# A change to a kernel

A Trainium2 kernel in Tile. Each change is traced through the code before it is run; then its result is given, and at the end why.

## The inputs

From the reference program:

~~~python
D_MODEL = 1024
BATCH = 1
SEQ = 512
DEPTH = 1
GRID_W = 64
CTX_LEN = 256
D_MIX = D_MODEL
D_POOL = D_MIX // 2
POOL_WINDOWS = (2, 4, 8, 16)
POOL_GW = D_POOL // len(POOL_WINDOWS)
D_ATTN = D_MIX - D_POOL
NA_HEADS = 8
NA_HEAD_DIM = D_ATTN // NA_HEADS
NA_KH_MAX = 8
NA_KW = 16
D_IN = D_POOL + 3 * D_ATTN
PEER_HEADS = 8
PEER_NKEYS = 128
PEER_N_EXPERTS = PEER_NKEYS * PEER_NKEYS
PEER_TOPK = 16
PEER_DKEY = 256
PEER_TOKEN_BLOCK = 128
N_MOD = 6
EPS = 1e-6
kernel_name = 'hybrid_pool_natten_peer_dit_layer'
_drawn_inputs = setup_inputs
def setup_inputs(seed: int = 0) -> dict:
    key = jax.random.key(seed)
    ks = jax.random.split(key, 18)
    f32 = jnp.float32
    D = D_MODEL
    def nrm(k, shape, s):
        return jax.random.normal(k, shape, f32) * s
    return {
        'x': nrm(ks[0], (BATCH, SEQ, D), 1.0),
        'c': nrm(ks[1], (BATCH, D), 1.0),
        'ctx': nrm(ks[2], (BATCH, CTX_LEN, D), 1.0),
        'c_ctx': nrm(ks[3], (D,), 1.0),
        'ada_w': nrm(ks[4], (DEPTH, D, N_MOD * D), 0.5 * D ** -0.5),
        'ada_b': nrm(ks[5], (DEPTH, N_MOD * D), 0.01),
        'norm1_g': 1.0 + nrm(ks[6], (DEPTH, D), 0.05),
        'w_in': nrm(ks[7], (DEPTH, D, D_IN), D ** -0.5),
        'pool_w': nrm(ks[8], (DEPTH, len(POOL_WINDOWS), POOL_GW, POOL_GW), POOL_GW ** -0.5),
        'pool_scale': 1.0 + nrm(ks[9], (DEPTH, D_POOL), 0.1),
        'na_rpb': nrm(ks[10], (DEPTH, NA_HEADS, 2 * NA_KH_MAX - 1, 2 * NA_KW - 1), 0.2),
        'w_out': nrm(ks[11], (DEPTH, D_MIX, D), D_MIX ** -0.5),
        'norm2_g': 1.0 + nrm(ks[12], (DEPTH, D), 0.05),
        'peer_wq': nrm(ks[13], (DEPTH, D, PEER_HEADS * PEER_DKEY), D ** -0.5),
        'peer_keys': nrm(ks[14], (DEPTH, PEER_HEADS, 2, PEER_NKEYS, PEER_DKEY // 2), (PEER_DKEY // 2) ** -0.5),
        'peer_u': nrm(ks[15], (DEPTH, PEER_N_EXPERTS, D), D ** -0.5),
        'peer_v': nrm(ks[16], (DEPTH, PEER_N_EXPERTS, D), 0.5),
        'final_g': 1.0 + nrm(ks[17], (D,), 0.05),
    }
def setup_inputs(seed=0):
    import zlib
    import numpy as np
    out = dict(_drawn_inputs(seed))
    spreads = {}
    factors = {'ctx': 2.667, 'ada_b': 4.277, 'norm1_g': 4.156, 'na_rpb': 8.0, 'norm2_g': 2.827}
    for name, (base, spread) in spreads.items():
        noise = np.random.default_rng([zlib.crc32(name.encode()), seed]).standard_normal(out[name].shape)
        drawn = base * np.exp(spread * noise) if base else spread * noise
        out[name] = jnp.asarray(drawn.astype(out[name].dtype))
    for name, factor in factors.items():
        out[name] = (out[name] * factor).astype(out[name].dtype)
    return out
~~~

## The kernel

This version passes the check below. Parts that the changes do not touch are left out, as marked.

~~~python
from contextlib import ExitStack
import concourse.bass as bass
import concourse.tile as tile
from concourse import mybir
F32 = mybir.dt.float32
F32R = mybir.dt.float32r
BF = mybir.dt.bfloat16
F16 = mybir.dt.float16
I32 = mybir.dt.int32
U32 = mybir.dt.uint32
AF = mybir.ActivationFunctionType
OP = mybir.AluOpType
AX = mybir.AxisListType
P = 128
D = 1024
KC = D // P
SEQ = 512
CTX = 256
H = 8
NK = 128
TOPK = 16
EPS = 1e-6
NEG = -1e30
TD = 384
NAHEAD = 48
AH0 = 24
AH1 = 1
GF, GA = 2, 1
GX = 5
ORDER = (0, 1, 4, 5, 6, 7, 2, 3)
BGS, BGO, BGQ = 3, 2, 3
TW = 32
NTB = TD // TW
TB = 16
GSCALE = 32768.0
WCH = 4
SIZES = [16 // (a + 1) for a in range(16)]
STARTS = [sum(SIZES[:a]) for a in range(16)]
NCAND = sum(SIZES)
WINDOWS = (2, 4, 8, 16)
def build(tc, A, out, taps=None):
    nc = tc.nc
    es = ExitStack()
    with es:
        _build(tc, nc, es, A, out, taps or {})
def _build(tc, nc, es, A, out, taps):
    PS = bass.MemoryType.PSUM
    persist = es.enter_context(tc.tile_pool(name="persist", bufs=1))
    stream = es.enter_context(tc.tile_pool(name="stream", bufs=1))
    dram = es.enter_context(tc.tile_pool(name="dram", bufs=1, space=bass.MemoryType.DRAM))
    ps1 = es.enter_context(tc.tile_pool(name="ps1", bufs=2, space=PS))
    def tap(name, ap):
        if name in taps:
            nc.sync.dma_start(taps[name], ap)
    act = nc.scalar.activation
    def mm3(o, lh, ll, rh, rl, start, stop):
        nc.tensor.matmul(o, lh, rh, start=start, stop=False)
        nc.tensor.matmul(o, lh, rl, start=False, stop=False)
        nc.tensor.matmul(o, ll, rh, start=False, stop=stop)
    def source(n):
        if n < -4:
            return A["w_in"][ORDER[n + 12]]
        if n < 0:
            return A["w_out"][n + 4]
        return A["wq"][n] if n < 8 else A["u4"][n - 8]
    NSRC = 8 + NK // 2
    raws, parts = {}, {}
    def ld(n):
        if n < NSRC:
            raws[n] = stream.tile([P, KC, 256], F32, tag="raw", name="raw", bufs=3)
            nc.sync.dma_start(raws[n], source(n))
    def sp_hi(n):
        if n < NSRC:
            hi = stream.tile([P, KC, 256], F32R, tag="whi", name="whi", bufs=2)
            act(hi, raws[n], AF.Copy)
            parts[n] = [hi, None]
    def sp_lo(n):
        if n < NSRC:
            lo = stream.tile([P, KC, 256], F32R, tag="wlo", name="wlo", bufs=2)
            nc.vector.tensor_sub(lo, raws.pop(n), parts[n][0].bitcast(F32))
            parts[n][1] = lo
    def advance(n):
        sp_hi(n + 1)
        sp_lo(n + 1)
        ld(n + 4)
    small = persist.tile([P, 276], F32, name="small")
    nc.sync.dma_start(small, A["small"])
    g1T, g2T, psc, adab = small[:, 0:8], small[:, 8:16], small[:, 16:20], small[:, 20:68]
    edge, ccr, identf = small[:, 68:132], small[:, 132:148], small[:, 148:276]
    mhalf = persist.tile([P, 8], F32, name="mhalf")
    nc.vector.memset(mhalf, -0.5)
    xq = [persist.tile([P, D], F32, name=f"xq{t}") for t in range(4)]
    modT = persist.tile([P, 48, 2], F32, name="modT")
    front = ExitStack()
    fp = front.enter_context(tc.tile_pool(name="front", bufs=1))
    psf = front.enter_context(tc.tile_pool(name="psf", bufs=2, space=PS))
    g2_dram = dram.tile([1, D], F32, name="g2_dram")
    g1row = persist.tile([P, D], F32, tag="row", name="g1row")
    a2 = persist.tile([P, KC], F32, name="a2")
    cc = persist.tile([P, KC, 2], F32, name="cc")
    ccf = cc.rearrange("p k c -> p (k c)")
    et = fp.tile([P, 16], F32, name="et")
# ... lines 103 to 106 left out
    ones = persist.tile([P, P], F32, name="ones")
    nc.vector.memset(ones, 1.0)
    def ada_gen(chunks, stage, new_acc):
        seq = [(c, k) for c in chunks for k in range(KC)]
        got = {}
        def fetch(i):
            if i < len(seq):
                c, k = seq[i]
                got[i] = stage()
                nc.sync.dma_start(got[i], A["ada"][c, k // 2, :, k % 2, :])
        for i in range(3):
            fetch(i)
        for i, (c, k) in enumerate(seq):
            row = c in (2, 5)
            if k == 0:
                acc = [new_acc() for _ in range(2)]
                if row:
                    for n in range(2):
                        nc.vector.memset(acc[n], 0.0)
                        nc.sync.dma_start(acc[n][0:1, :], A["ada_b"][c:c + 1, n * 512:(n + 1) * 512])
                    yield 1
            for n in range(2):
                w = got[i][:, n * 512:(n + 1) * 512]
                if k == 0 and not row:
                    nc.vector.tensor_scalar(acc[n], w, cc[:, k, 0:1], None, op0=OP.mult)
                else:
                    nc.vector.scalar_tensor_tensor(acc[n], w, cc[:, k, 0:1], acc[n], op0=OP.mult, op1=OP.add)
                if n == 1:
                    got.pop(i)
                    fetch(i + 3)
                yield 1
            if k < KC - 1:
                continue
            if row:
                for n in range(2):
                    hs = slice(n * 512, (n + 1) * 512)
                    pt = ps1.tile([P, 512], F32, tag="p1", name="prow")
                    if c == 2:
                        nc.tensor.matmul(pt, ones, acc[n], start=True, stop=True)
                        act(g1row[:, hs], pt, AF.Copy)
                    else:
                        nc.tensor.matmul(pt[0:1, :], ones[:, 0:1], acc[n], start=True, stop=True)
                        act(acc[n][0:1, :], pt[0:1, :], AF.Copy)
                        nc.sync.dma_start(g2_dram[:, hs], acc[n][0:1, :])
                    yield 1
            else:
                pt = ps1.tile([P, 512], F32, tag="p1", name="pcol")
                for m in range(KC):
                    nc.tensor.matmul(pt[:, m:m + 1], acc[m // 4][:, (m % 4) * P:(m % 4 + 1) * P], ones[:, 0:1],
                                     start=True, stop=True)
                nc.vector.tensor_add(modT[:, 8 * c:8 * c + 8, 0], pt[:, 0:8], adab[:, 8 * c:8 * c + 8])
                if c == 4:
                    nc.vector.scalar_tensor_tensor(a2, modT[:, 32:40, 0], 1.0, g2T, op0=OP.add, op1=OP.mult)
                yield 1
    back = []
    def bg(n):
        while n > 0 and back:
            if next(back[0], 0) == 0:
                back.pop(0)
            else:
                n -= 1
    def flush():
        bg(1 << 20)
    ws = {}
    cxt = []
    def ld_x(t):
        nc.sync.dma_start(xq[t], A["x"][t * P:(t + 1) * P, :])
    def ld_c(t):
        c_ = fp.tile([P, D], F32, tag="KS", name="cx", bufs=4)
        nc.sync.dma_start(c_, A["ctx"][t * P:(t + 1) * P, :])
        cxt.append(c_)
    VNA = fp.tile([P, 6, 512], F32, name="vn")
    VN = [VNA[:, t, :] for t in range(6)]
    XR = [fp.tile([P, 2, SEQ], F32, tag="QH", name="xr", bufs=4) for _ in range(4)]
    hhi = persist.tile([P, KC, SEQ], F32R, tag="hhi", name="hhi")
    hlo = persist.tile([P, KC, SEQ], F32R, tag="hlo", name="hlo")
# ... lines 183 to 187 left out
    for c, kp in ((0, 0), (1, 0), (0, 1), (1, 1), (0, 2), (0, 3), (1, 2)):
        if c == 0:
            ws[c, kp] = stream.tile([P, 2, D], F32, tag="wlo" if kp % 2 else "whi", name="aw0", bufs=2)
        else:
            ws[c, kp] = stream.tile([P, 2, D], F32, tag="raw", name="aw1", bufs=3)
        nc.sync.dma_start(ws[c, kp], A["ada"][c, kp])
    def rstd_of(x, pool):
        st = pool.tile([P, 2], F32, tag="st", name="st", bufs=4)
        scr = pool.tile([P, D], BF, tag="pool", name="sq", bufs=3)
        act(scr, x, AF.Square, accum_out=st[:, 0:1])
        nc.vector.tensor_scalar(st[:, 1:2], st[:, 0:1], 1.0 / D, EPS, op0=OP.mult, op1=OP.add)
        nc.gpsimd.tensor_tensor(st[:, 0:1], st[:, 1:2], mhalf[:, 0:1], op=OP.pow)
        return st[:, 0:1]
    def edges(t):
        return t.rearrange("p (a c) -> p a c", c=64)[:, ::7, :]
    def diag(tiles):
        dg = fp.tile([P, 4, P], F32, tag="pr", name="dg", bufs=3)
        rs = [rstd_of(x, fp) for x in tiles]
        for t, r in enumerate(rs):
            nc.vector.tensor_scalar(dg[:, t, :], identf, r, None, op0=OP.mult)
        return dg
    def raw_T(tiles, dg, raw_of, runs, ks):
        for k in ks:
            pt = psf.tile([P, 512], F32, tag="TOS"[k % 3], name="pT")
            for t, x in enumerate(tiles):
                nc.tensor.matmul(pt[:, t * P:(t + 1) * P], x[:, k * P:(k + 1) * P], dg[:, t, :], start=True, stop=True)
            for dst, src in runs:
                if len(tiles) == 4:
                    act(dst(raw_of(k)), src(pt), AF.Copy)
                else:
                    nc.vector.tensor_copy(dst(raw_of(k)), src(pt))
    def modulate(k, raw_of, e, hi, lo):
        r = raw_of(k)
        act(r, r, AF.Identity, bias=modT[:, k, e:e + 1], scale=am1[:, k, e:e + 1])
        nc.vector.tensor_copy(hi[:, k, :], r)
        nc.vector.tensor_sub(lo[:, k, :], r, hi[:, k, :].bitcast(F32))
    craw = VNA[:, 0:4, :].rearrange("p a (b c) -> p (a b) c", c=CTX)
    c_of = lambda k: craw[:, k, :]
    x_of = lambda k: XR[k // 2][:, k % 2, :]
    xruns = [(lambda t: t[:, 64:448], lambda p: p[:, 0:384]),
             (edges, lambda p: p[:, 384:512].rearrange("p (a c) -> p a c", c=64))]
    dgc = diag(cxt)
    raw_T(cxt, dgc, c_of, [(lambda t: t, lambda p: p[:, :CTX])], range(KC))
    dgx = diag(xq)
    acc0 = fp.tile([P, 2, D], F32, tag="m8", name="aacc2", bufs=2)
    pts = [ps1.tile([P, 512], F32, tag="p1", name="pada") for _ in range(2)]
    def ada0(kp, e):
        for j in range(2):
            k = 2 * kp + j
            if k == 0:
                nc.vector.tensor_scalar(acc0[:, e, :], ws[0, kp][:, j, :], cc[:, k, e:e + 1], None, op0=OP.mult)
            else:
                nc.vector.scalar_tensor_tensor(acc0[:, e, :], ws[0, kp][:, j, :], cc[:, k, e:e + 1], acc0[:, e, :],
                                               op0=OP.mult, op1=OP.add)
    def ada1(kp):
        for j in range(2):
            k = 2 * kp + j
            for n in range(2):
                nc.tensor.matmul(pts[n][0:2, :], cc[:, k, :], ws[1, kp][:, j, n * 512:(n + 1) * 512],
                                 start=k == 0, stop=k == KC - 1)
    def mod_col(e):
        pt = psf.tile([P, 512], F32, tag="TO"[e], name="pcol2")
        for k in range(KC):
            nc.tensor.matmul(pt[:, k:k + 1], acc0[:, e, k * P:(k + 1) * P], ones[:, 0:1], start=True, stop=True)
        return lambda: nc.vector.tensor_add(modT[:, 0:8, e], pt[:, 0:8], adab[:, 0:8])
    raw_T(xq, dgx, x_of, xruns, range(0, 4))
    ada0(0, 0)
    ada0(0, 1)
    ada1(0)
    ld(-12)
    ws[1, 3] = fp.tile([P, 2, D], F32, tag="m8", name="aw1", bufs=2)
    for e in range(2):
        nc.sync.dma_start(ws[1, 3][:, e, :], A["ada"][1, 3][:, e, :])
    raw_T(xq, dgx, x_of, xruns, range(4, 6))
    ada0(1, 0)
    ada0(1, 1)
    ada1(1)
    ld(-11)
    raw_T(xq, dgx, x_of, xruns, range(6, 8))
    for kp in (2, 3):
        ada0(kp, 0)
        ada0(kp, 1)
    ada1(2)
    sp_hi(-12)
    sp_lo(-12)
    ld(-10)
    ld(-9)
    ada1(3)
    mod_col(0)()
    rows = [fp.tile([2, 512], F32, tag="pr", name="arow", bufs=3) for _ in range(2)]
    pt = psf.tile([P, 512], F32, tag="O", name="pada2")
    act(rows[0], pts[0][0:2, :], AF.Copy)
    nc.vector.tensor_copy(rows[1], pts[1][0:2, :])
    for k in range(KC):
# ... lines 282 to 284 left out
    am1 = fp.tile([P, KC, 2], F32, name="am1")
# ... lines 286 to 288 left out
    chi = fp.tile([P, KC, CTX], F32R, tag="m8", name="chi", bufs=2)
    clo = fp.tile([P, KC, CTX], F32R, tag="m8", name="clo", bufs=2)
    KS, QH, QL = [], [], []
    halves = (slice(0, 64), slice(64, 128))
    def k_parts(jj, cs, p):
        for e in range(2):
            r, o = halves[e], halves[1 - e]
            act(KS[jj][r, e, cs], p[r, :], AF.Copy)
            nc.vector.tensor_sub(KS[jj][o, e, cs], p[r, :], KS[jj][r, e, cs].bitcast(F32))
    def q_parts(jj, p):
        if jj % 2 == 0:
            QL.append(fp.tile([P, 4, SEQ], F32R, tag="m8", name="ql", bufs=2))
        QH.append(fp.tile([P, 2, SEQ], F32R, tag="QH", name="qh", bufs=4))
        ql = QL[jj // 2][:, (jj % 2) * 2:(jj % 2) * 2 + 2, :]
        for e in range(2):
            r, o = halves[e], halves[1 - e]
            for d, s in ((lambda z: z[:, 0:384], lambda z: z[:, 64:448]),
                         (lambda z: z[:, 384:512].rearrange("p (a c) -> p a c", c=64), edges)):
                act(d(QH[jj][r, e, :]), s(p[r, :]), AF.Copy, scale=0.125)
                nc.vector.scalar_tensor_tensor(d(ql[r, e, :]), s(p[r, :]), 0.125, d(QH[jj][r, e, :]).bitcast(F32),
                                               op0=OP.mult, op1=OP.subtract)
                yield 1
            act(QH[jj][o, e, :], QH[jj][r, e, :].bitcast(F32), AF.Copy)
            nc.vector.tensor_copy(ql[o, e, :], ql[r, e, :].bitcast(F32))
            yield 1
    def run(gen):
        for _ in gen:
            pass
    xps = []
    def pooling(g, x):
        w = WINDOWS[g]
        pw = fp.tile([P, P], F32, tag="pw", name="pw", bufs=2)
        nc.sync.dma_start(pw, A["pool_w"][g])
        s = fp.tile([P, 528], F32, tag="pool", name="pl", bufs=3)
        nc.vector.tensor_add(s[:, 1:528], x[:, 0:527], x[:, 1:528])
        yield 1
        lo_, hi_ = 1, 528
        step = 1
        while step * 2 < w:
            s2 = fp.tile([P, 528], F32, tag="pool", name="pl", bufs=3)
            a, b = lo_ + step, hi_ - step
            nc.vector.tensor_add(s2[:, a:b], s[:, a - step:b - step], s[:, a + step:b + step])
            s, lo_, hi_, step = s2, a, b, step * 2
            yield 1
        hw = w // 2
        nc.vector.tensor_mul(s[:, 8:8 + hw], s[:, 8:8 + hw], edge[:, g * 16:g * 16 + hw])
        nc.vector.tensor_mul(s[:, 520 - hw:520], s[:, 520 - hw:520], edge[:, g * 16 + 8:g * 16 + 8 + hw])
        po = fp.tile([P, 512], F32, tag="pool", name="po", bufs=3)
        sv = s[:, 8:520].rearrange("p (r c) -> p c r", c=64)
        xv = x[:, 8:520].rearrange("p (r c) -> p c r", c=64)
        pv = po.rearrange("p (c r) -> p c r", r=8)
        for d0, s0, n in ((0, 8, 48), (48, 0, 8), (56, 56, 8)):
            nc.vector.scalar_tensor_tensor(pv[:, d0:d0 + n, :], sv[:, s0:s0 + n, :], 1.0 / w, xv[:, s0:s0 + n, :],
                                           op0=OP.mult, op1=OP.subtract)
            if d0 == 0:
                yield 1
        yield 1
        pt = ps1.tile([P, 512], F32, tag="p1", name="pp")
        nc.tensor.matmul(pt, pw, po, start=True, stop=True)
        act(x[:, 0:512], pt, AF.Copy, scale=psc[:, g:g + 1])
        yield 1
    def mm_cols(pt, n, j, ks=range(KC), ctx=False):
        whi, wlo = parts[n]
        cs = slice(j * P, (j + 1) * P)
        sh, sl = (chi, clo) if ctx else (hhi, hlo)
        for k in ks:
            mm3(pt, whi[:, k, cs], wlo[:, k, cs], sh[:, k, :], sl[:, k, :], k == 0, k == KC - 1)
    def pz(tag="S"):
        return psf.tile([P, 512], F32, tag=tag, name="pz")
    def pool_in(jj, pt):
        xp = fp.tile([P, 528], F32, tag="xp", name="xp", bufs=4)
        nc.vector.memset(xp[:, 0:8], 0.0)
        nc.vector.memset(xp[:, 520:528], 0.0)
        act(xp[:, 8:520].rearrange("p (r c) -> p r c", c=64), pt.rearrange("p (c r) -> p r c", r=8), AF.Copy)
        xps.append(xp)
        back.append(pooling(jj, xp))
    first = [pz(), pz()]
    for k in range(KC):
        modulate(k, x_of, 0, hhi, hlo)
        for j in range(2):
            mm_cols(first[j], -12, j, [k])
    mod1()
    sp_hi(-11)
    for j in range(2):
        pool_in(j, first[j])
    sp_lo(-11)
    ld(-8)
    for k in range(KC):
        modulate(k, c_of, 1, chi, clo)
    back.insert(0, ada_gen((2, 3), lambda: fp.tile([P, D], F32, tag="QH", name="adk", bufs=4),
                           lambda: fp.tile([P, 512], F32, tag="pr", name="aacc", bufs=3)))
    for i in range(1, 7):
        n = i - 12
        sec, half = divmod(ORDER[i], 2)
        if sec == 1:
            flush()
        groups = []
        if sec == 3:
            for t in range(6):
                def mm_v(pt, t=t):
                    sh, sl = (hhi, hlo) if t < 4 else (chi, clo)
                    c0 = (t if t < 4 else t - 4) * P
                    for k in range(KC):
                        mm3(pt[:, :256], sh[:, k, c0:c0 + P], sl[:, k, c0:c0 + P], parts[n][0][:, k, :],
                            parts[n][1][:, k, :], k == 0, k == KC - 1)
                groups.append((mm_v, lambda pt, t=t: act(VN[t][:, half * 256:half * 256 + 256], pt[:, :256], AF.Copy)))
        else:
            for j in range(2):
                jj = half * 2 + j
                if sec == 2:
                    KS.append(fp.tile([P, 2, SEQ + CTX], F32R, tag="KS", name="ks", bufs=4))
                evac = {0: lambda pt, jj=jj: pool_in(jj, pt), 1: lambda pt, jj=jj: run(q_parts(jj, pt)),
                        2: lambda pt, jj=jj: k_parts(jj, slice(0, SEQ), pt)}[sec]
                groups.append((lambda pt, j=j: mm_cols(pt, n, j), evac))
                if sec == 2:
                    groups.append((lambda pt, j=j: mm_cols(pt[:, :CTX], n, j, ctx=True),
                                   lambda pt, jj=jj: k_parts(jj, slice(SEQ, SEQ + CTX), pt[:, :CTX])))
        for x, (mm, evac) in enumerate(groups):
            pt = pz()
            mm(pt)
            if x == 0:
                advance(n)
            evac(pt)
            bg(BGS)
    mixh = persist.tile([P, KC, SEQ], F32R, tag="hhi", name="mixh")
    mixl = persist.tile([P, KC, SEQ], F32R, tag="hlo", name="mixl")
    btile = []
    for i in range(2):
        b = fp.tile([P, 3, 256], F32, name=f"bt{i}")
        nc.vector.memset(b[:, 1, :], 0.0)
        btile.append(b)
    bts = {}
    def scores(h, b):
        j, e = divmod(h, 2)
        ks, bs = KS[j][:, e, :], slice(b * P, (b + 1) * P)
        qh, ql = QH[j][:, e, bs], QL[j // 2][:, (j % 2) * 2 + e, bs]
        if b == 0:
            bts[h] = btile[h % 2]
            nc.sync.dma_start(bts[h][:, ::2, :], A["bias"][h].rearrange("b p n -> p b n"))
        bt = bts[h]
        sp = psf.tile([P, 512], F32, tag="S", name="ps")
        kc = ks[:, SEQ:SEQ + CTX]
        if b < 3:
            pieces, kb = [(sp[:, 0:256], ks[:, b * P:b * P + 256]), (sp[:, 256:512], kc)], [b, b + 1, 4, 5]
        else:
            ends = ks[:, :SEQ].rearrange("p (a n) -> p a n", n=P)[:, ::3, :]
            pieces, kb = [(sp[:, 0:256], kc), (sp[:, 256:512].rearrange("p (a n) -> p a n", n=P), ends)], [4, 5, 0, 3]
        for o, kk in pieces:
            nc.tensor.matmul(o, qh, kk, start=True, stop=False)
            nc.tensor.matmul(o, ql, kk, start=False, stop=True)
        pr = fp.tile([P, 512], F32, tag="pr", name="pr", bufs=3)
        st = fp.tile([P, 4], F32, tag="ast", name="ast", bufs=6)
        bias_ap = bt[:, b // 3:b // 3 + 2, :].rearrange("p a n -> p (a n)")
        nc.vector.tensor_tensor_reduce(pr, sp, bias_ap, op0=OP.add, op1=OP.min, scale=-1.0,
                                       scalar=3.0e38, accum_out=st[:, 0:1])
        act(pr, pr, AF.Exp, scale=-1.0, bias=st[:, 0:1], accum_out=st[:, 2:3])
        return h, b, pr, kb, st
    def norm(h, b, pr, kb, st):
        nc.vector.reciprocal(st[:, 3:4], st[:, 2:3])
        nc.vector.tensor_scalar(pr, pr, st[:, 3:4], None, op0=OP.mult)
        return h, b, pr, kb
    def turn(h, b, pr, kb):
        tp = psf.tile([P, 512], F32, tag="T", name="tp")
        for j in range(4):
            nc.tensor.transpose(tp[:, j * P:(j + 1) * P], pr[:, j * P:(j + 1) * P], identf)
        pT = fp.tile([P, 528], F32, tag="pool", name="pT", bufs=3)[:, :512]
        act(pT, tp, AF.Copy)
        return h, b, pT, kb
    ops = {}
    def values(h, b, pT, kb):
        if h % 2 == 0 and b == 0:
            ops[h // 2] = psf.tile([P, 512], F32, tag="O", name="op")
        op = ops[h // 2]
        e = (h % 2) * 64
        for j in range(4):
            nc.tensor.matmul(op[e:e + 64, b * P:(b + 1) * P], VN[kb[j]][:, h * 64:(h + 1) * 64],
                             pT[:, j * P:(j + 1) * P], start=j == 0, stop=j == 3)
        if h % 2 == 1 and b == 3:
            k = 4 + h // 2
            act(mixh[:, k, :], op, AF.Copy)
            nc.vector.tensor_sub(mixl[:, k, :], op, mixh[:, k, :].bitcast(F32))
    A_, B_, C_ = {}, {}, {}
    def att_scores(n):
        A_[n] = scores(n // 4, n % 4)
    def att_norm(n):
        if n in A_:
            B_[n] = norm(*A_.pop(n))
    def pool_out():
        for g in range(4):
            act(mixh[:, g, :], xps[g][:, 0:512], AF.Copy)
            yield 1
            nc.vector.tensor_sub(mixl[:, g, :], xps[g][:, 0:512], mixh[:, g, :].bitcast(F32))
            yield 1
    def wo_mm(pt, g, t, ks):
        ts_ = slice(t * P, (t + 1) * P)
        whi, wlo = parts[g - 4]
        for k in ks:
            mm3(pt[:, :256], mixh[:, k, ts_], mixl[:, k, ts_], whi[:, k, :], wlo[:, k, :], k == 0, k == KC - 1)
    flush()
    p2, p3 = pz("T"), pz("O")
    mm_cols(p2, -5, 0)
    advance(-5)
    att_scores(0)
    mm_cols(p3, -5, 1, range(0, 4))
    run(q_parts(2, p2))
    att_scores(1)
    att_norm(0)
    mm_cols(p3, -5, 1, range(4, 8))
    back.append(q_parts(3, p3))
    back.append(pool_out())
    wo = {}
    for n in range(2, 4 * H + 3):
        if n < 4 * H:
            att_scores(n)
        att_norm(n - 1)
        if n >= 4 * H and n < 4 * H + 2:
            t = n - 4 * H
            wo[t] = ps1.tile([P, 512], F32, tag="p1", name="po")
            wo_mm(wo[t], 0, t, range(7))
        if n - 2 in B_:
            C_[n - 2] = turn(*B_.pop(n - 2))
        if n - 3 in C_:
            values(*C_.pop(n - 3))
        if n % 2 == 0:
            bg(1)
    flush()
    back.append(ada_gen((4,), lambda: fp.tile([P, D], F32, tag="QH", name="adk", bufs=4),
                        lambda: fp.tile([P, 512], F32, tag="KS", name="aacc", bufs=4)))
    wo[2] = pz()
    wo_mm(wo[2], 0, 2, range(7))
    dg = fp.tile([P, 4, P], F32, tag="KS", name="dg2", bufs=4)
    n2 = {}
    def n2_sq(t):
        st = fp.tile([P, 2], F32, tag="st", name="st", bufs=4)
        scr = fp.tile([P, D], BF, tag="pool", name="sq", bufs=3)
        act(scr, xq[t], AF.Square, accum_out=st[:, 0:1])
        n2[t] = st
    def n2_pow(t):
        if t in n2:
            st = n2[t]
            nc.vector.tensor_scalar(st[:, 1:2], st[:, 0:1], 1.0 / D, EPS, op0=OP.mult, op1=OP.add)
            nc.gpsimd.tensor_tensor(st[:, 0:1], st[:, 1:2], mhalf[:, 0:1], op=OP.pow)
    def n2_dg(t):
        if t in n2:
            nc.vector.tensor_scalar(dg[:, t, :], identf, n2[t][:, 0:1], None, op0=OP.mult)
    for g in range(4):
        cs = slice(g * 256, (g + 1) * 256)
        for t in range(4):
            if t in wo:
                pt = wo.pop(t)
                wo_mm(pt, g, t, [7])
            else:
                pt = pz()
                wo_mm(pt, g, t, range(KC))
            if t == 0:
                advance(g - 4)
            tmp = fp.tile([P, 512], F32, tag="pr", name="otmp", bufs=3)
            nc.vector.tensor_mul(tmp[:, :256], pt[:, :256], g1row[:, cs])
# ... lines 547 to 551 left out
            else:
                bg(BGO)
        if g == 2:
            flush()
    for t in range(4):
        tap(f"x1_{t}", xq[t])
    hhi = persist.tile([P, KC, SEQ], F32R, tag="hhi", name="h2hi")
    hlo = persist.tile([P, KC, SEQ], F32R, tag="hlo", name="h2lo")
    h2D = persist.tile([P, D], F32, tag="row", name="h2D")
    tmps = {}
    def n2_T(pt, k, ts_):
        for t in ts_:
            nc.tensor.matmul(pt[:, t * P:(t + 1) * P], xq[t][:, k * P:(k + 1) * P], dg[:, t, :], start=True, stop=True)
    def n2_mod(pt, k):
        tmp = fp.tile([P, 512], F32, tag="pr", name="htmp", bufs=3)
        act(tmp, pt, AF.Identity, bias=modT[:, 24 + k, 0:1], scale=a2[:, k:k + 1])
        nc.vector.tensor_copy(hhi[:, k, :], tmp)
        nc.vector.tensor_sub(hlo[:, k, :], tmp, hhi[:, k, :].bitcast(F32))
        tmps[k] = tmp
    def n2_keep(k):
        pt = psf.tile([P, 512], F32, tag="O", name="pD")
        nc.tensor.transpose(pt[:, 0:P], tmps.pop(k)[:, 384:512], identf)
        act(h2D[:, k * P:(k + 1) * P], pt[:, 0:P], AF.Copy)
    n2_pow(3)
    n2_dg(2)
    pre = [pz("T"), pz("T")]
    for k in range(2):
        n2_T(pre[k], k, range(3))
    n2_dg(3)
    pq = [ps1.tile([P, 512], F32, tag="p1", name="pa") for _ in range(2)]
    for k in range(KC):
# ... lines 583 to 585 left out
        else:
            pt = pz("T")
            n2_T(pt, k, range(4))
        n2_mod(pt, k)
        if k > 0:
            n2_keep(k - 1)
            for j in range(2):
                mm_cols(pq[j], 0, j, [k - 1])
        if k == 4:
            sp_hi(1)
            sp_lo(1)
            ld(4)
    n2_keep(KC - 1)
    for j in range(2):
        mm_cols(pq[j], 0, j, [KC - 1])
    tap("h2D", h2D)
    front.close()
    late = es.enter_context(tc.tile_pool(name="late", bufs=1))
    w_dram = dram.tile([NTB, P, NK, TW], F32, name="w_dram")
    a_dram = dram.tile([NAHEAD // 2, P, 2, TD], F32, name="a_dram")
    def prod(n, half, cols):
        whi, wlo = parts[n]
        cs = slice(half * P, half * P + P)
        pt = ps1.tile([P, 512], F32, tag="p1", name="pa")
        for k in range(KC):
            mm3(pt[:, :cols], whi[:, k, cs], wlo[:, k, cs], hhi[:, k, :cols], hlo[:, k, :cols], k == 0, k == KC - 1)
        return pt
    route = ExitStack()
    kp = route.enter_context(tc.tile_pool(name="route", bufs=1))
    psk = route.enter_context(tc.tile_pool(name="psk", bufs=2, space=PS))
    rank = kp.tile([P, 32], F32, name="rank")
    nc.sync.dma_start(rank, A["rank"])
    SV = [(late if t == 3 else kp).tile([P, 16, 16], F32, name=f"sv{t}") for t in range(4)]
    SI = [(late if t == 3 else kp).tile([P, 16, 16], U32, name=f"si{t}") for t in range(4)]
    rankb = late.tile([P, 2, 16], F16, name="rankb")
    iot16 = late.tile([P, 16], F16, name="iot16")
    nc.gpsimd.iota(iot16, pattern=[[1, 16]], base=0, channel_multiplier=0, allow_small_or_imprecise_dtypes=True)
    nc.vector.tensor_copy(rankb, rank.rearrange("p (a r) -> p a r", r=16))
    TBS = (3, 0, 1, 2)
    score = ExitStack()
    qp = score.enter_context(tc.tile_pool(name="score", bufs=1))
    keyt, qts = {}, {}
    def wq_unit(hp):
        if hp % 2 == 0:
            keyt[hp // 2] = qp.tile([P, 2, NK], F32, tag="keys", name="keys", bufs=4)
            nc.sync.dma_start(keyt[hp // 2], A["keys"][:, hp:hp + 2, :])
        pt = prod(hp // 2, hp % 2, SEQ) if hp > 1 else pq[hp]
        qts[hp] = qp.tile([P, SEQ], F32, tag="qT", name="pqT", bufs=8)
        act(qts[hp], pt, AF.Copy)
    def top16(rows):
        for o in (0, 8):
            for v, x, r in rows:
                nc.vector.max(v[:, o:o + 8], r)
            for v, x, r in rows:
                nc.vector.max_index(x[:, o:o + 8], v[:, o:o + 8], r)
            if o == 0:
                for v, x, r in rows:
                    nc.vector.match_replace(r, v[:, 0:8], r, -3.4e38)
    def topk_unit(q, t):
        sp = psk.tile([P, 512], F32, tag="S", name="psc")
        for j in range(4):
            hp = 4 * q + j
            nc.tensor.matmul(sp[:, j * P:(j + 1) * P], qts[hp][:, t * P:(t + 1) * P], keyt[hp // 2][:, hp % 2, :],
                             start=True, stop=True)
        sc = qp.tile([P, 4, NK], F32, tag="sc", name="sc", bufs=2)
        act(sc, sp.rearrange("p (a n) -> p a n", n=NK), AF.Copy)
        top16([(SV[t][:, 4 * q + j, :], SI[t][:, 4 * q + j, :], sc[:, j, :]) for j in range(4)])
    state = dict(ahead=0, pair=None)
    def ahead_unit():
        i = state["ahead"]
        if i >= NAHEAD:
            return
        state["ahead"] += 1
        n, e = divmod(i, 2)
        if e == 0:
            sp_lo(8 + n + 1)
            ld(8 + n + 4)
            state["pair"] = late.tile([P, 2, TD], F32, tag="a2", name="apair", bufs=2)
        pt = prod(8 + n, e, TD)
        act(state["pair"][:, e, :], pt[:, :TD], AF.Gelu)
        if e == 1:
            nc.scalar.dma_start(a_dram[n], state["pair"])
            if i < NAHEAD - 1:
                sp_hi(8 + n + 2)
    back.append(ada_gen((5,), lambda: qp.tile([P, D], F32, tag="adk", name="adk", bufs=4),
                        lambda: qp.tile([P, 512], F32, tag="aacc", name="aacc", bufs=2)))
    for u in range(20):
        if u < 16:
            if u % 2 == 0 and u > 0:
                sp_lo(u // 2 + 1)
                ld(u // 2 + 4)
            wq_unit(u)
            if u % 2 == 1:
                sp_hi(u // 2 + 2)
            if u > 1:
                bg(BGQ)
        else:
            ahead_unit()
        if u >= 4:
            topk_unit((u - 4) // 4, TBS[(u - 4) % 4])
        if u == 15:
            flush()
    score.close()
    wp_ = route.enter_context(tc.tile_pool(name="wbuild", bufs=1))
    iota = wp_.tile([P, NK, 4], F16, name="iota")
    nc.gpsimd.iota(iota, pattern=[[1, NK], [0, 4]], base=0, channel_multiplier=0,
                   allow_small_or_imprecise_dtypes=True)
    ED = persist.tile([P, P], I32, name="eD")
    GD = persist.tile([P, P], F32, name="gD")
    slots = {}
    post = []
    BUFS = {"cand": 1, "sib": 1, "dsi": 1}
    TAGS = {"geb": ("ohi", 1), "prd": ("G", 4)}
    def new_route(name, shape, dt):
        tag, bufs = TAGS.get(name, (name, BUFS.get(name, 2)))
        return wp_.tile(shape, dt, tag=tag, name=name, bufs=bufs)
    def decode(t, new):
# ... lines 703 to 712 left out
        top16([(tv[:, h, :], pos[:, h, :], cand[:, h, :]) for h in range(H)])
        yield
        ge = new("ge", [P, H, 16], F32)
        gs = new("gs", [P, H], F32)
        nc.vector.tensor_sub(ge, tv, tv[:, :, 0:1].to_broadcast([P, H, 16]))
        act(ge, ge, AF.Exp)
        yield
        sib = new("sib", [P, H, 2, 16], F16)
        nc.vector.tensor_copy(sib.rearrange("p h s k -> p (h s) k"), SI[t])
# ... lines 722 to 729 left out
        def tree(dst):
            n = 8
            while n > 1:
                nc.vector.tensor_add(prd[:, :, :, 0:n], prd[:, :, :, 0:n], prd[:, :, :, n:2 * n])
                n //= 2
            nc.vector.tensor_add(dst, prd[:, :, :, 0], prd[:, :, :, 1])
# ... lines 736 to 743 left out
        nc.vector.tensor_mul(gate, ge, gs[:, :, None].to_broadcast([P, H, 16]))
        yield
        nc.vector.tensor_mul(prd, geb, rankb[:, 1, None, None, :].to_broadcast(B4))
        bN = new("bN", [P, H, 16], F16)
        tree(bN)
        nc.vector.tensor_sub(bN, posb, bN)
        yield
        nc.vector.tensor_tensor(geb, bN[:, :, :, None].to_broadcast(B4),
                                iot16[:, None, None, :].to_broadcast(B4), op=OP.is_ge)
# ... lines 753 to 755 left out
        if t == 3:
# ... lines 757 to 759 left out
            tap("gD", GD)
            yield
            return
        yield
        flat = lambda z: z.rearrange("p h k -> p (h k)")
        tp = psk.tile([P, 512], F32, tag="S", name="ptr")
        for j, z in enumerate((iN, jN, gate)):
            nc.tensor.transpose(tp[:, j * P:(j + 1) * P], flat(z), identf)
        sl = kp.tile([P, 4, P], F16, name=f"sl{t}")
        act(sl[:, 0:2, :], tp[:, 0:256].rearrange("p (a n) -> p a n", n=P), AF.Copy)
        gT = new("gT", [P, P], F32)
        act(gT, tp[:, 256:384], AF.Copy, scale=GSCALE)
        act(sl[:, 2, :], gT, AF.Copy)
        slots[t] = sl
        post.append(lambda: nc.vector.tensor_sub(sl[:, 3, :], gT, sl[:, 2, :]))
    BSH = [P, TB // 4, NK, 4]
    iotab = iota[:, None, :, :].to_broadcast(BSH)
    stgs = {}
    def wbatch_dve(t, tb):
        sl = slots[t]
        def bc(m):
            v = sl[:, m, tb * TB:(tb + 1) * TB].rearrange("p (q x) -> p q x", x=4)
            return v[:, :, None, :].to_broadcast(BSH)
        ohi = wp_.tile(BSH, F16, tag="ohi", name="ohi", bufs=1)
        ohj = wp_.tile(BSH, F16, tag="ohj", name="ohj", bufs=2)
        nc.vector.tensor_tensor(ohi, iotab, bc(0), op=OP.is_equal)
        nc.vector.tensor_tensor(ohj, iotab, bc(1), op=OP.is_equal)
        G = []
        for m in range(2):
            gm = wp_.tile(BSH, F16, tag="G", name="gm", bufs=4)
            nc.vector.tensor_mul(gm, ohi, bc(2 + m))
            G.append(gm)
        return t, tb, ohj, G
    def wbatch_pe(t, tb, ohj, G):
        w, b = divmod(tb * TB, TW)
        if b == 0:
            stgs[0] = wp_.tile([P, NK, TW], F32, tag="stg", name="stg", bufs=2)
        stg = stgs[0]
        for q in range(TB // 4):
            wp = psk.tile([P, 4, P], F32, tag="W", name="wp", bufs=4)
# ... lines 800 to 803 left out
            o0 = b + q * 4
            act(stg[:, :, o0:o0 + 4], wp.rearrange("p t i -> p i t"), AF.Copy, scale=1.0 / GSCALE)
        if b + TB == TW:
            nc.scalar.dma_start(w_dram[t * (P // TW) + w], stg)
    def wphase():
        pend = None
        for t in (0, 1, 2):
            for tb in range(P // TB):
                nxt = wbatch_dve(t, tb)
                if pend is not None:
                    wbatch_pe(*pend)
                pend = nxt
                yield 1
        wbatch_pe(*pend)
        yield
    ystep, YN = 0, 18
    for t in (0, 1, 2):
        for _ in decode(t, new_route):
            ystep += 1
            while post:
                post.pop()()
            while state["ahead"] < 4 + (AH0 - 4) * ystep // YN:
                ahead_unit()
    g2row = late.tile([P, D], F32, name="g2row")
    nstep = 3 * P // TB + 1
    while post:
        post.pop()()
    for x, _ in enumerate(wphase()):
        while (NAHEAD - AH1 - state["ahead"]) > (NAHEAD - AH1 - AH0) * (nstep - 1 - x) // nstep:
# ... lines 833 to 836 left out
    mp = es.enter_context(tc.tile_pool(name="mainp", bufs=1))
    psa = es.enter_context(tc.tile_pool(name="psa", bufs=1, space=PS))
    acc = [[psa.tile([P, 512], F32, name=f"acc{t}_{c}") for c in range(2)] for t in range(TD // P)]
    accD = mp.tile([P, D], F32, name="accD")
    dots = persist.tile([P, P], F32, name="dots")
# ... lines 842 to 844 left out
    def g_issue(m):
        if m < len(gops):
            kind, s = gops[m]
            r = mp.tile([P, D], F32, tag="gr", name="gr", bufs=4)
            grows[m] = r
            nc.gpsimd.indirect_dma_start(out=r, out_offset=None, in_=A[kind],
                                         in_offset=bass.IndirectOffsetOnAxis(ap=ED[:, s:s + 1], axis=0))
    def g_use(m):
        kind, s = gops[m]
        r = grows.pop(m)
        if kind == "u":
            nc.vector.scalar_tensor_tensor(r, r, 1.0, h2D, op0=OP.mult, op1=OP.mult, accum_out=dots[:, s:s + 1])
            if s % 16 == 15:
                c = slice(s - 15, s + 1)
                act(wD[:, c], dots[:, c], AF.Gelu)
                nc.vector.tensor_mul(wD[:, c], wD[:, c], GD[:, c])
        else:
            nc.vector.scalar_tensor_tensor(accD, r, wD[:, s:s + 1], accD, op0=OP.mult, op1=OP.add)
# ... lines 863 to 865 left out
    for f in range(2, nf):
        while ia < na and ia * (nf - 1) < (f - 1) * na:
            order.append(ia)
            ia += 1
        order.append(na + f)
    order += list(range(ia, na))
    seq = [g * WCH + c for g in order for c in range(WCH)]
# ... lines 873 to 887 left out
    def issue(k):
# ... lines 889 to 893 left out
        if ring[k] == 0:
            r = stream.tile([P, KC * 256], F32, tag="raw", name="raw", bufs=3)
        else:
            r = mp.tile([P, KC * 256], F32, tag="vraw", name="vraw", bufs=2)
# ... lines 898 to 905 left out
    def consumed(kind, n):
        assert loads[done[0]] == (kind, n)
        issue(done[0] + 5)
        done[0] += 1
    alist = [i // 2 for i in seq if i < NAHEAD and i % 2 == 0]
    aidx = [0]
    def load_a():
        if aidx[0] < len(alist):
            n = alist[aidx[0]]
            aidx[0] += 1
            ap_ = late.tile([P, 2, TD], F32, tag="a2", name="apair2", bufs=2)
            nc.sync.dma_start(ap_, a_dram[n])
            avals[2 * n], avals[2 * n + 1] = ap_[:, 0, :], ap_[:, 1, :]
    def m_w(x):
        if x < NK and x % WCH == 0:
            i = seq[x]
            wt = mp.tile([P, NTB, WCH, TW], F32, tag="wt", name="wt", bufs=2)
            nc.sync.dma_start(wt, w_dram[:, :, i:i + WCH, :].rearrange("b j i t -> j b i t"))
            for c in range(WCH):
                wts[i + c] = wt[:, :, c, :]
    def m_u(x):
        if x < NK and seq[x] >= NAHEAD and seq[x] % 2 == 0:
            n = seq[x] // 2
            if parts[8 + n][1] is None:
                sp_lo(8 + n)
                consumed("u", n)
    def m_uh(x):
        if x < NK and seq[x] >= NAHEAD and seq[x] % 2 == 0 and 8 + seq[x] // 2 not in parts:
            sp_hi(8 + seq[x] // 2)
    def m_a(x):
        if x < NK and seq[x] >= NAHEAD:
            i = seq[x]
            pt = prod(8 + i // 2, i % 2, TD)
            avals[i] = late.tile([P, TD], F32, tag="a1", name="a1", bufs=2)
            act(avals[i], pt[:, :TD], AF.Gelu)
    def m_vh(x):
        if x < NK:
            vh = mp.tile([P, D], F32R, tag="vh", name="vh", bufs=3)
            act(vh, vrs[seq[x]], AF.Copy)
            vs[seq[x]] = [vh, None]
    def m_vl(x):
        if x < NK:
            i = seq[x]
            vl = mp.tile([P, D], F32R, tag="vl", name="vl", bufs=3)
            nc.vector.tensor_sub(vl, vrs.pop(i), vs[i][0].bitcast(F32))
            vs[i][1] = vl
            if i % 2 == 1:
                consumed("v", i // 2)
    def m_wa(x):
        if x < NK:
            i = seq[x]
            av = avals[i].rearrange("p (b t) -> p b t", t=TW)
            nc.vector.tensor_mul(av, av, wts.pop(i))
            wah = mp.tile([P, TD], F32R, tag="wah", name="wah", bufs=3)
            act(wah, avals[i], AF.Copy)
            was[i] = [wah, None]
    def m_wl(x):
        if x < NK:
            i = seq[x]
            wal = mp.tile([P, TD], F32R, tag="wal", name="wal", bufs=3)
            nc.vector.tensor_sub(wal, avals.pop(i), was[i][0].bitcast(F32))
            was[i][1] = wal
            if i < NAHEAD and i % 2 == 1:
                load_a()
    def m_c(x, tbs, cols=(0, 1)):
        wah, wal = was[seq[x]]
        vh, vl = vs[seq[x]]
        for t in tbs:
            ts_ = slice(t * P, (t + 1) * P)
            for c in cols:
                cs = slice(c * 512, (c + 1) * 512)
                mm3(acc[t][c], wah[:, ts_], wal[:, ts_], vh[:, cs], vl[:, cs], x == 0, x == NK - 1)
    fgrow = []
    fin = {}
    def fin_g():
        nc.sync.dma_start(g2row, bass.AP(tensor=g2_dram.tensor, offset=g2_dram.offset, ap=[[0, P], [1, D]]))
        fgrow.append(stream.tile([P, KC * 256], F32, tag="raw", name="fgrow", bufs=3)[:, :D])
        nc.sync.dma_start(fgrow[0], bass.AP(tensor=A["fg"].tensor, offset=A["fg"].offset, ap=[[0, P], [1, D]]))
    def fin_y(t, c):
        if c == 0:
            fin[t] = (mp.tile([P, D], F32, tag="gr", name="y", bufs=4), mp.tile([P, 4], F32, tag="fst", name="fst", bufs=4))
        y, st = fin[t]
        cs = slice(c * 512, (c + 1) * 512)
        nc.vector.tensor_mul(y[:, cs], accD[:, cs] if t == 3 else acc[t][c], g2row[:, cs])
        nc.vector.tensor_add(y[:, cs], y[:, cs], xq[t][:, cs])
        scr = mp.tile([P, 512], F32, tag="wt", name="sq", bufs=2)
        act(scr, y[:, cs], AF.Square, accum_out=st[:, c:c + 1])
    def fin_z(t, c):
        y, st = fin[t]
        cs = slice(c * 512, (c + 1) * 512)
        (nc.gpsimd if t == 1 else nc.vector).tensor_tensor(y[:, cs], y[:, cs], fgrow[0][:, cs], op=OP.mult)
        if c == 0:
            nc.vector.tensor_scalar(st[:, 2:3], st[:, 0:1], 1.0 / D, EPS, op0=OP.mult, op1=OP.add)
    def fin_o(t):
        y, st = fin[t]
        nc.vector.scalar_tensor_tensor(st[:, 2:3], st[:, 1:2], 1.0 / D, st[:, 2:3], op0=OP.mult, op1=OP.add)
        nc.gpsimd.tensor_tensor(st[:, 3:4], st[:, 2:3], mhalf[:, 0:1], op=OP.pow)
        for c in range(2):
            cs = slice(c * 512, (c + 1) * 512)
            if t == 2:
                nc.vector.tensor_scalar(y[:, cs], y[:, cs], st[:, 3:4], None, op0=OP.mult)
            else:
                act(y[:, cs], y[:, cs], AF.Copy, scale=st[:, 3:4])
            (nc.sync if c else nc.scalar).dma_start(out[t * P:(t + 1) * P, cs], y[:, cs])
# ... lines 1010 to 1013 left out
    gbuf = [mp.tile([P, D], F32, tag="gr", name="gr", bufs=4) for _ in range(4)]
# ... lines 1015 to 1095 left out
def _orders():
    import numpy as np
    tp = np.concatenate([np.arange(64, 448), np.arange(0, 64), np.arange(448, 512)])
    col, row = tp // 8, tp % 8
    return row * 64 + col
# ... lines 1101 to 1105 left out
    def cols(w, g):
        return w.reshape(KC, P, -1, g).transpose(2, 1, 0, 3)
    def colv(v):
        return v.reshape(-1, P).T
# ... lines 1110 to 1113 left out
    bias = np.full((H, 2, P, 256), NEG, f)
# ... lines 1115 to 1159 left out
def make(arrays, taps=()):
    import concourse.bacc as _bacc
    nc = _bacc.Bacc("TRN2", target_bir_lowering=False, num_devices=1)
    A = {k: nc.dram_tensor("in_" + k, v.shape, mybir.dt.from_np(v.dtype), kind="ExternalInput").ap()
         for k, v in arrays.items()}
    out = nc.dram_tensor("out_0", (SEQ, D), F32, kind="ExternalOutput").ap()
    T = {k: nc.dram_tensor(k, s, dt, kind="ExternalOutput").ap() for k, s, dt in taps}
    with tile.TileContext(nc) as tc:
        build(tc, A, out, T)
    return nc
def kernel(**inputs):
    import numpy as np
    from concourse.bass_utils import run_bass_kernel_spmd as _run
    arrays, perm = _layout(inputs)
    nc = make(arrays)
    r = _run(nc, [{"in_" + k: v for k, v in arrays.items()}], core_ids=[0])
    got = r.results[0]["out_0"]
    res = np.empty((1, SEQ, D), np.float32)
    res[0, perm] = got
    return res
~~~

## The check

Each version is built for the chip and then run in the instruction-level simulator with its race detector on. The run must end, and the outputs must be finite and agree with the reference within bounds. A version can fail by a data race, a semaphore race, a deadlock, NaN or inf, wrong values, a read of memory that it has not written, or a refusal by the build. The simulator fills memory that was never written with NaN and refuses most reads of bytes that still belong to an earlier tile. Tile gives a tile its slot at its first write; tiles of one tag take their slots in the order in which the code first writes them, while other ready work may be reordered; a deadlock over slots is found when the kernel is built.

## Change 1, to the kernel above

~~~diff
--- before.py
+++ after.py
@@ -1,3 +1,4 @@
+import itertools
 from contextlib import ExitStack
 import concourse.bass as bass
 import concourse.tile as tile
@@ -28,7 +29,7 @@
 GF, GA = 2, 1
 GX = 5
 ORDER = (0, 1, 4, 5, 6, 7, 2, 3)
-BGS, BGO, BGQ = 3, 2, 3
+BGS, BGO = 4, 2
 TW = 32
 NTB = TD // TW
 TB = 16
@@ -113,9 +114,11 @@
             if i < len(seq):
                 c, k = seq[i]
                 got[i] = stage()
-                nc.sync.dma_start(got[i], A["ada"][c, k // 2, :, k % 2, :])
+                nc.gpsimd.dma_start(got[i], A["ada"][c, k // 2, :, k % 2, :])
         for i in range(3):
             fetch(i)
+        return ada_steps(seq, got, fetch, new_acc)
+    def ada_steps(seq, got, fetch, new_acc):
         for i, (c, k) in enumerate(seq):
             row = c in (2, 5)
             if k == 0:
@@ -137,6 +140,7 @@
                 yield 1
             if k < KC - 1:
                 continue
+            yield from (1, 1, 1)
             if row:
                 for n in range(2):
                     hs = slice(n * 512, (n + 1) * 512)
@@ -342,7 +346,7 @@
                                            op0=OP.mult, op1=OP.subtract)
             if d0 == 0:
                 yield 1
-        yield 1
+        yield from (1, 1, 1)
         pt = ps1.tile([P, 512], F32, tag="p1", name="pp")
         nc.tensor.matmul(pt, pw, po, start=True, stop=True)
         act(x[:, 0:512], pt, AF.Copy, scale=psc[:, g:g + 1])
@@ -368,6 +372,8 @@
         for j in range(2):
             mm_cols(first[j], -12, j, [k])
     mod1()
+    back.append(ada_gen((2, 3, 4), lambda: fp.tile([P, D], F32, tag="QH", name="adk", bufs=4),
+                        lambda: fp.tile([P, 512], F32, tag="pr", name="aacc", bufs=3)))
     sp_hi(-11)
     for j in range(2):
         pool_in(j, first[j])
@@ -375,8 +381,7 @@
     ld(-8)
     for k in range(KC):
         modulate(k, c_of, 1, chi, clo)
-    back.insert(0, ada_gen((2, 3), lambda: fp.tile([P, D], F32, tag="QH", name="adk", bufs=4),
-                           lambda: fp.tile([P, 512], F32, tag="pr", name="aacc", bufs=3)))
+    turns = 0
     for i in range(1, 7):
         n = i - 12
         sec, half = divmod(ORDER[i], 2)
@@ -404,12 +409,16 @@
                     groups.append((lambda pt, j=j: mm_cols(pt[:, :CTX], n, j, ctx=True),
                                    lambda pt, jj=jj: k_parts(jj, slice(SEQ, SEQ + CTX), pt[:, :CTX])))
         for x, (mm, evac) in enumerate(groups):
-            pt = pz()
+            pt = pz("STO"[turns % 3])
+            turns += 1
             mm(pt)
             if x == 0:
-                advance(n)
+                sp_hi(n + 1)
             evac(pt)
             bg(BGS)
+            if x == len(groups) // 2 - 1:
+                sp_lo(n + 1)
+                ld(n + 4)
     mixh = persist.tile([P, KC, SEQ], F32R, tag="hhi", name="mixh")
     mixl = persist.tile([P, KC, SEQ], F32R, tag="hlo", name="mixl")
     btile = []
@@ -417,15 +426,18 @@
         b = fp.tile([P, 3, 256], F32, name=f"bt{i}")
         nc.vector.memset(b[:, 1, :], 0.0)
         btile.append(b)
-    bts = {}
+    def ld_bias(h):
+        if h < H:
+            nc.sync.dma_start(btile[h % 2][:, ::2, :], A["bias"][h].rearrange("b p n -> p b n"))
+    ld_bias(0)
+    ld_bias(1)
     def scores(h, b):
         j, e = divmod(h, 2)
         ks, bs = KS[j][:, e, :], slice(b * P, (b + 1) * P)
         qh, ql = QH[j][:, e, bs], QL[j // 2][:, (j % 2) * 2 + e, bs]
-        if b == 0:
-            bts[h] = btile[h % 2]
-            nc.sync.dma_start(bts[h][:, ::2, :], A["bias"][h].rearrange("b p n -> p b n"))
-        bt = bts[h]
+        if b == 0 and h > 0:
+            ld_bias(h + 1)
+        bt = btile[h % 2]
         sp = psf.tile([P, 512], F32, tag="S", name="ps")
         kc = ks[:, SEQ:SEQ + CTX]
         if b < 3:
@@ -465,9 +477,10 @@
                              pT[:, j * P:(j + 1) * P], start=j == 0, stop=j == 3)
         if h % 2 == 1 and b == 3:
             k = 4 + h // 2
-            act(mixh[:, k, :], op, AF.Copy)
-            nc.vector.tensor_sub(mixl[:, k, :], op, mixh[:, k, :].bitcast(F32))
+            later.append([lambda: act(mixh[:, k, :], op, AF.Copy),
+                          lambda: nc.vector.tensor_sub(mixl[:, k, :], op, mixh[:, k, :].bitcast(F32))])
     A_, B_, C_ = {}, {}, {}
+    later = []
     def att_scores(n):
         A_[n] = scores(n // 4, n % 4)
     def att_norm(n):
@@ -489,18 +502,26 @@
     mm_cols(p2, -5, 0)
     advance(-5)
     att_scores(0)
-    mm_cols(p3, -5, 1, range(0, 4))
-    run(q_parts(2, p2))
+    mm_cols(p3, -5, 1, range(0, 3))
     att_scores(1)
     att_norm(0)
-    mm_cols(p3, -5, 1, range(4, 8))
+    mm_cols(p3, -5, 1, range(3, 6))
+    att_scores(2)
+    att_norm(1)
+    run(q_parts(2, p2))
+    mm_cols(p3, -5, 1, range(6, 8))
+    C_[0] = turn(*B_.pop(0))
     back.append(q_parts(3, p3))
     back.append(pool_out())
     wo = {}
-    for n in range(2, 4 * H + 3):
+    for n in range(3, 4 * H + 3):
         if n < 4 * H:
             att_scores(n)
         att_norm(n - 1)
+        if later and n < 4 * H + 2:
+            later[0].pop(0)()
+            if not later[0]:
+                later.pop(0)
         if n >= 4 * H and n < 4 * H + 2:
             t = n - 4 * H
             wo[t] = ps1.tile([P, 512], F32, tag="p1", name="po")
@@ -509,10 +530,12 @@
             C_[n - 2] = turn(*B_.pop(n - 2))
         if n - 3 in C_:
             values(*C_.pop(n - 3))
-        if n % 2 == 0:
+        if n % 2 == 0 or n < 10:
             bg(1)
+    for step in itertools.chain(*later):
+        step()
     flush()
-    back.append(ada_gen((4,), lambda: fp.tile([P, D], F32, tag="QH", name="adk", bufs=4),
+    back.append(ada_gen((5,), lambda: fp.tile([P, D], F32, tag="QH", name="adk", bufs=4),
                         lambda: fp.tile([P, 512], F32, tag="KS", name="aacc", bufs=4)))
     wo[2] = pz()
     wo_mm(wo[2], 0, 2, range(7))
@@ -667,8 +690,6 @@
             nc.scalar.dma_start(a_dram[n], state["pair"])
             if i < NAHEAD - 1:
                 sp_hi(8 + n + 2)
-    back.append(ada_gen((5,), lambda: qp.tile([P, D], F32, tag="adk", name="adk", bufs=4),
-                        lambda: qp.tile([P, 512], F32, tag="aacc", name="aacc", bufs=2)))
     for u in range(20):
         if u < 16:
             if u % 2 == 0 and u > 0:
@@ -677,14 +698,10 @@
             wq_unit(u)
             if u % 2 == 1:
                 sp_hi(u // 2 + 2)
-            if u > 1:
-                bg(BGQ)
         else:
             ahead_unit()
         if u >= 4:
             topk_unit((u - 4) // 4, TBS[(u - 4) % 4])
-        if u == 15:
-            flush()
     score.close()
     wp_ = route.enter_context(tc.tile_pool(name="wbuild", bufs=1))
     iota = wp_.tile([P, NK, 4], F16, name="iota")
~~~

### Trace

1. The hunks, in order.
- `import itertools` is added. `BGS` goes 3 to 4 and `BGQ` disappears.
- `ada_gen`: the stage DMA moves from `nc.sync` to `nc.gpsimd`. The body becomes `ada_steps`, so the three first fetches run at the call. Three empty yields precede the chunk's matmuls.
- `pooling`: one yield before the `pp` matmul becomes three.
- First generator: chunks (2, 3, 4), appended before the two poolings (tags QH and pr).
- Projection loop: `pz("STO"[turns % 3])` replaces tag S. `advance` is split into `sp_hi` at x == 0 and `sp_lo`/`ld` at mid-list.
- Bias: `ld_bias(0)` and `ld_bias(1)` come up front, then `ld_bias(h + 1)` at b == 0.
- `values`: the evacuation of `op` is deferred into `later`.
- Attention prologue: three scores and one turn come before a loop starting at 3. `bg(1)` also runs for n < 10.
- The chunk 5 generator moves from `qp` to the wo phase (tags QH and KS). The `bg`/`flush` calls in the wq loop are removed.

2. Eager fetch. Three `adk` tiles of tag QH (4 slots) follow four `XR` tiles. Could a fetch overwrite an unread XR? The call stands after `for k in range(KC): modulate(k, x_of, 0, hhi, hlo)`, the last user of XR, so each DMA waits for its slot's release. Later, `got.pop(i)` then `fetch(i + 3)` leaves i+1, i+2 and i+3 live, with i already read by both halves. Four slots suffice. The DMA is F32 to F32 into SBUF, legal from the gpsimd queue, and a [128, 1024] tile makes few descriptors. The data still reaches its reader through a tracked wait on the DMA. The shared port that can delay GpSimd's descriptors (the Trainium skill, SBUF page) costs time and forms no cycle.

3. Generator order. The old `insert(0, ...)` put ada before pool 0 and pool 1. The new append precedes `pool_in`, which appends them. The order is ada, pool0, pool1, then pool2 and pool3 at i = 1, as before. `next(back[0], 0)` gets 1 from each `yield from (1, 1, 1)`, so no generator is popped early.

4. Chunk steps. Chunk 2 has 1+16+3+2 = 22 steps; chunks 3 and 4 have 16+3+1 = 20 each, 62 in all. The `pr` tag has three slots: chunk 2 takes two, chunk 3 takes the third and one released, and chunk 4 likewise. Does foreground work take `pr` or `pool` slots while these are held over the empty yields? In the i loop, q_parts, k_parts, V evacuation and pool_in use neither. Scores use `pr`, but the `flush()` before `p2, p3` ends everything in `back`. That closes it.

5. QH against q tiles. ORDER[6] = 2 gives sec 1 at i = 6, and `if sec == 1: flush()` drains ada before the first q tile. So all 24 adk tiles precede the first `qh`. QL takes m8 slots from chi and clo, last read at i = 5.

6. Loop PSUM. psf tags S, T and O with two slots each give 6 banks, and ps1 gives 2, total 8, unchanged. Each group is evacuated before the next is begun. `first` takes both S slots and `pool_in` reads them; turn 0 is S after that. The left-out `mod1` is called before any T or O of the loop. Then p2 takes T and p3 takes O.

7. Split advance. The lists have 2, 4 or 6 groups, so `len // 2 - 1` is 0, 1 or 2, always reached. First trip, n = -11: raws hold -10, -9, -8; `sp_hi(-10)` reads, `sp_lo(-10)` pops, `ld(-7)` takes the slot. Middle, n = -8, gives -7 and then ld(-4). Last, n = -6: `sp_hi(-5)`, `sp_lo(-5)`, `ld(-2)`; then `mm_cols(p2, -5, 0)` has both parts. Each whi/wlo slot reused belongs to n-1, whose matmuls are done in program order.

8. Bias. `btile[0]` and `btile[1]` are filled for heads 0 and 1. At h = 1, b = 0, `ld_bias(2)` writes btile[0], last read by scores(0, 3). At h = 4, `ld_bias(5)` writes btile[1], read last by scores(3, 3). At h = 7, `if h < H` skips 8. Row 1 keeps its memset zeros, as the DMA writes `::2`. The write after read is on the same tile, hence tracked.

9. Attention prologue. Scores 0, 1, 2 take the three `pr` slots. Does scores(3) find one? `C_[0] = turn(*B_.pop(0))` reads pr 0 before the loop, so yes. At n, turn(n-3) has already run at n-1, so the pattern holds. At n = 3, A_ holds 2, B_ holds 1, C_ holds 0: norm(2), turn(1), values(0). At n = 34, values(31) runs. Turn(0) takes the second T slot; turn(1) can take p2's, which `run(q_parts(2, p2))` has read. QH[2] exists before head 4.

10. p3 and tag O. op0 takes the second O slot at n = 3. op1 is first written by values(8) at n = 11 and needs p3 free. q_parts(3) reads p3 for the last time in its fifth step; `n < 10` gives a step at each n from 3, so the fifth is at n = 7. No cycle. QH[3] is complete at n = 8, before scores(24).

11. Deferred evacuation. Does the lambda see a later `k` or `op`? Both are locals of that `values` call, so each call has its own cells. values(7) is at n = 10; the act runs at n = 11, the sub at n = 12. op2 starts at n = 19, after op0's release. values(23) at n = 26 gives steps at 27 and 28, before `wo_mm(..., range(7))` at n = 32 reads mixh[6]. values(31) at n = 34 is finished by `itertools.chain(*later)` before any `[7]` matmul. pool_out needs 6+8 = 14 steps; by n = 30 there are 7+11 = 18, so mixh[0..3] are written too. mixh replaces hhi, whose last reads, p3's matmuls, are all before the loop.

12. Chunk 5 in the wo phase. The QH tiles were last read by scores(31) at n = 31, before the fetches. KS has four slots: two aacc and dg2 fit. ps1 is held by wo[0] and wo[1] until g = 0; the new generator asks for `p1` only after 1+16+3 steps, and `BGO` is 2. Lines 547 to 551 are partly left out, but `if g == 2: flush()` drains it before `pq` and `front.close()`. The row DMA fills `acc[n][0:1, :]` after the memset on the same tile. g2_dram is written once and read in `fin_g`.

13. Moved results. a2 is written in chunk 4 from modT[32:40], after the tensor_add of that chunk, and is read only in `n2_mod`. g1row is produced before sec 1, and h2D takes its `row` slot after the wo loop. With `back` empty after g == 2, the removed `flush()` at u == 15 carries no work, and the printed lines show no other use of BGQ. The `qp` pool only shrinks.

14. Weighing. No step left a fault. The riskiest new access is the deferred read of `op` into mixh, which could have come after a matmul reading it or after slot reuse; it is closed by the steps at n = 11, 12 and the `itertools.chain(*later)` loop. Next is the early reuse of QH by the eager fetches, closed by the modulate loop in front. The forecast is a pass, with leftover doubt on the omitted lines.

Verdict before the run: it passes the check (chance of passing: 88 in 100).

### Result

The version passed the check.

## Why change 1 passed

A near version deadlocked:

~~~text
DeadlockException: Deadlock detected!
Tile adk_2232 (needed by I-2233, InstDMACopy from kernel.py::117) is waiting for a slot of tag 'QH' of pool 'front' (bufs=4); all of that tag's slots are held by adk_2230, qh_1352, qh_1455, qh_1527.
Tile op_1688 (needed by I-1689, InstMatmult from kernel.py::476) is waiting for a slot of tag 'O' of pool 'psf' (bufs=2); all of that tag's slots are held by op_1499, pz_1374.
If the tiles on a line above must be live at the same time, raise bufs= for their tag or give some of them another tag.
  line 1191, in kernel: nc = make(arrays)
  line 1184, in make: with tile.TileContext(nc) as tc:
~~~

From that version to this one:

~~~diff
--- before.py
+++ after.py
@@ -531,5 +531,5 @@
         if n - 3 in C_:
             values(*C_.pop(n - 3))
-        if n % 2 == 0:
+        if n % 2 == 0 or n < 10:
             bg(1)
     for step in itertools.chain(*later):
~~~

The tight place is tag `O`, two slots, at the start of the attention loop. `p3 = pz("O")` holds one and `op` of the first head pair holds the other. The next `op` is first written by `values(8)`, at n = 11. `q_parts(3, p3)` reads `p3` last in its fifth step.

With `if n % 2 == 0 or n < 10:` the steps fall at n = 3, 4, 5, 6, 7, so `p3` is free before n = 11. With `if n % 2 == 0:` and a loop that starts at 3, they fall at n = 4, 6, 8, 10, 12. The first pair's `op` is no help: `later` runs its `act` at n = 11 and its `tensor_sub` at n = 12. Both last reads then stand in the code behind the write that needs a slot.

The message fits: `op_1688` waits for `O`, held by `op_1499` and `pz_1374`, likely the second pair's `op`, the first pair's `op` and `p3`. The `adk_2232` line is likely a later consequence. The kernel before the change was safe on both counts: its loop began at 2, putting the fifth step at n = 10, and `values(7)` itself issued the last reads of the first pair's `op`, also at n = 10. The rule comes from the code's order and the message; why no reordering rescued the near version is not printed.

On a chip. No chip run of this version is shown, and a pass in the simulator leaves that open.

The trace in hindsight. The forecast was right. Step 10 decided it: the fifth step at n = 7 against the first write of the second `op` at n = 11, recounted and correct. Step 11 gives the other half, the first `op` held until the sub at n = 12.

Step 12 says "g2_dram is written once"; two DMAs write it, one for each half `hs`, each half once. Step 14 names "the deferred read of `op` into mixh" as the riskiest access; the near run shows it to be the `O` slot that `p3` must give up before n = 11.

Steps 6 and 12 rested partly on left-out lines, `mod1` and the wo loop's background branch. The pass settles those doubts for the simulator only.

To carry over. When a loop's first trip moves or an evacuation is deferred, recount at which trip each holder of a PSUM tag gets its last read, background generator steps included, and compare it with the trip that first writes the next tile of that tag.
